# A change to a kernel

A Trainium2 kernel in Tile. Each change is traced through the code before it is run; then its result is given, and at the end why.

## The inputs

From the reference program:

~~~python
D_MODEL = 1024
BATCH = 1
SEQ = 2048
DEPTH = 1
GRID_W = 64
CTX_LEN = 256
HEAD_DIM = 64
D_MIX = D_MODEL
A_WIDTH = D_MIX // 4
B_WIDTH = 3 * D_MIX // 8
C_WIDTH = D_MIX - A_WIDTH - B_WIDTH
A_BLOCKS = A_WIDTH // HEAD_DIM
B_HEADS = B_WIDTH // HEAD_DIM
C_HEADS = C_WIDTH // HEAD_DIM
CONV_W = 4
CONV_PAD_LEFT = 2
LRU_C = 8.0
GLA_RANK = 16
GLA_TAU = 16.0
CHUNK = 64
D_FF = 4 * D_MODEL
POS_BASE = 10000.0
EPS = 1e-6
SPLIT_SIZES = [A_WIDTH] * 2 + [B_WIDTH] * 4 + [GLA_RANK] + [C_WIDTH] * 4 + [C_HEADS] * 4
D_IN = sum(SPLIT_SIZES)
kernel_name = "hybrid_rglru_gla_mlstm_dit"
_drawn_inputs = setup_inputs
def setup_inputs(seed: int = 0) -> dict:
    key = jax.random.key(seed)
    ks = jax.random.split(key, 24)
    def nrm(k, shape, s):
        return s * jax.random.normal(k, shape, jnp.float32)
    x = nrm(ks[0], (BATCH, SEQ, D_MODEL), 1.0)
    c = nrm(ks[1], (BATCH, D_MODEL), 1.0)
    ctx = nrm(ks[2], (BATCH, CTX_LEN, D_MODEL), 1.0)
    c_ctx = nrm(ks[3], (D_MODEL,), 1.0)
    ada_w = nrm(ks[4], (DEPTH, D_MODEL, 6 * D_MODEL), D_MODEL ** -0.5)
    ada_b = nrm(ks[5], (DEPTH, 6 * D_MODEL), 0.01)
    norm1_g = 1.0 + nrm(ks[6], (DEPTH, D_MODEL), 0.02)
    norm2_g = 1.0 + nrm(ks[7], (DEPTH, D_MODEL), 0.02)
    w_in = nrm(ks[8], (DEPTH, D_MODEL, D_IN), D_MODEL ** -0.5)
    conv_w = nrm(ks[9], (DEPTH, CONV_W, A_WIDTH), CONV_W ** -0.5)
    conv_b = nrm(ks[10], (DEPTH, A_WIDTH), 0.01)
    lru_gate_w = nrm(ks[11], (DEPTH, 2, 2, A_BLOCKS, HEAD_DIM, HEAD_DIM), HEAD_DIM ** -0.5)
    lru_gate_b = nrm(ks[12], (DEPTH, 2, 2, A_WIDTH), 0.01)
    p = jax.random.uniform(ks[13], (DEPTH, 2, A_WIDTH), jnp.float32, 0.9, 0.999)
    lru_lambda = jnp.log(p) - jnp.log1p(-p)
    gla_w2 = nrm(ks[14], (DEPTH, 2, GLA_RANK, B_WIDTH), GLA_RANK ** -0.5)
    gla_b2 = 2.0 + nrm(ks[15], (DEPTH, 2, B_WIDTH), 0.1)
    i_bias = nrm(ks[16], (DEPTH, 2, C_HEADS), 0.1)
    f_bias = jnp.linspace(3.0, 6.0, C_HEADS, dtype=jnp.float32) + nrm(ks[17], (DEPTH, 2, C_HEADS), 0.1)
    mlstm_gate_b = jnp.stack([i_bias, f_bias], axis=2)
    head_norm_g = 1.0 + nrm(ks[18], (DEPTH, D_MIX), 0.02)
    w_out = nrm(ks[19], (DEPTH, D_MIX, D_MODEL), D_MIX ** -0.5)
    mlp_w1 = nrm(ks[20], (DEPTH, D_MODEL, D_FF), D_MODEL ** -0.5)
    mlp_w2 = nrm(ks[21], (DEPTH, D_FF, D_MODEL), D_FF ** -0.5)
    final_g = 1.0 + nrm(ks[22], (D_MODEL,), 0.02)
    return {"x": x, "c": c, "ctx": ctx, "c_ctx": c_ctx, "ada_w": ada_w, "ada_b": ada_b,
            "norm1_g": norm1_g, "norm2_g": norm2_g, "w_in": w_in, "conv_w": conv_w, "conv_b": conv_b,
            "lru_gate_w": lru_gate_w, "lru_gate_b": lru_gate_b, "lru_lambda": lru_lambda,
            "gla_w2": gla_w2, "gla_b2": gla_b2, "mlstm_gate_b": mlstm_gate_b, "head_norm_g": head_norm_g,
            "w_out": w_out, "mlp_w1": mlp_w1, "mlp_w2": mlp_w2, "final_g": final_g}
def setup_inputs(seed=0):
    import zlib
    import numpy as np
    out = dict(_drawn_inputs(seed))
    spreads = {}
    factors = {'ada_b': 2.709,
     'norm1_g': 3.212,
     'norm2_g': 11.104,
     'conv_b': 8.0,
     'lru_gate_b': 51.105,
     'head_norm_g': 22.028,
     'final_g': 8.161}
    for name, (base, spread) in spreads.items():
        noise = np.random.default_rng([zlib.crc32(name.encode()), seed]).standard_normal(out[name].shape)
        drawn = base * np.exp(spread * noise) if base else spread * noise
        out[name] = __import__('jax').numpy.asarray(drawn.astype(out[name].dtype))
    for name, factor in factors.items():
        out[name] = (out[name] * factor).astype(out[name].dtype)
    return out
~~~

## The kernel

This version passes the check below. Parts that the changes do not touch are left out, as marked.

~~~python
import math
from collections import deque
from contextlib import ExitStack
import numpy as np
import concourse.bass as bass
import concourse.tile as tile
from concourse import mybir
from concourse._compat import with_exitstack
F32 = mybir.dt.float32
F32R = mybir.dt.float32r
I32 = mybir.dt.int32
AF = mybir.ActivationFunctionType
# ... lines 13 to 16 left out
P = 128
# ... lines 18 to 20 left out
CTX = 256
T = SEQ + CTX
FF = 4096
EPS = 1e-6
PRI = 4000
# ... lines 26 to 33 left out
NCH = T // P
# ... lines 35 to 56 left out
class Filler:
    def __init__(self):
        self.gens, self.done, self.late, self.debt, self.left = deque(), set(), [], 0.0, 0.0
    def add(self, name, gen, amount):
        self.gens.append((name, gen))
        self.left += amount
# ... lines 63 to 90 left out
def body(ctx: ExitStack, tc: tile.TileContext, I, out, dbg=None, stage=99):
# ... lines 92 to 96 left out
    psst = ExitStack()
# ... lines 98 to 106 left out
    with tc.high_priority(2 * PRI):
        nc.sync.dma_start(ident, I["ident"])
    nc.scalar.preload_act_table_set("natural_log_exp_and_others")
    def spool(stack, name, side="right", bufs=1):
        return stack.enter_context(tc.tile_pool(name=name, bufs=bufs, side=side, reuse_waits="tile"))
    def psum(stack, name):
        return stack.enter_context(tc.tile_pool(name=name, bufs=1, space=PSUM, reuse_waits="tile"))
# ... lines 114 to 118 left out
    hlat = ExitStack()
    hp = spool(hlat, "hp", "left")
    for g in (1, 2, 3):
        alloc_h(hp, g)
    wstack = ExitStack()
    wp = spool(wstack, "wp")
    evs = ExitStack()
    ev = spool(evs, "ev")
    hctx = ExitStack()
    alloc_h(spool(hctx, "hp0"), 0)
    p0 = ExitStack()
    sm = spool(p0, "sm")
    nrm = spool(p0, "nrm")
    adst = ExitStack()
    adp = spool(adst, "adp")
    cr = sm.tile([2 * KC, P], F32, name="cr")
    with tc.high_priority(2 * PRI):
# ... lines 136 to 163 left out
    for i, (nm, ap) in enumerate(srcs):
        n = ap.shape[0]
        with tc.high_priority(PRI + 1000):
# ... lines 167 to 189 left out
    with tc.high_priority(PRI + 1200):
        nc.sync.dma_start(posc, I["pos_c"])
    def add_pos(pool, posc, i, xt, bufs=2):
        prow = pool.tile([P, 512], F32, name="prow", bufs=bufs)
        for hf in range(2):
# ... lines 195 to 212 left out
    tiles = [(g, j) for g in range(5) for j in range(GRP[g][1] // P)]
    xts = {}
    NA = 4
    for t_ in tiles[:NA]:
        with tc.high_priority(PRI + 1000):
            xts[t_] = norm_in(*t_)
    pm0 = psum(adst, "pm0")
    mps = [pm0.tile([P, 512], F32, name=f"m{i}") for i in range(4)]
    for k in range(KC):
        for j in range(4):
            i = 4 * k + j
            with tc.high_priority(PRI + 1500):
# ... lines 225 to 241 left out
    adst.close()
    alloc_h(spool(hlat, "hp4", "left"), 4)
# ... lines 244 to 251 left out
    def load_half(src, pieces, cols, hf, pool=None, early=False):
        with tc.high_priority(PRI if early else PRIW):
            raw = evt().rearrange("p (k c) -> p k c", c=P) if early and cols == P else wp.tile([P, 4, P], F32, name="wraw", bufs=2)
            if cols < P:
                nc.vector.memset(raw, 0.0)
            for c0, dst, n in pieces:
                nc.sync.dma_start(raw[:, :, dst:dst + n],
                                  src[512 * hf:512 * hf + 512, c0:c0 + n].rearrange("(k p) c -> p k c", p=P))
            hi = (pool or wp).tile([P, 4, P], F32R, name="whi", bufs=1 if pool else 3)
            lo = (pool or wp).tile([P, 4, P], F32R, name="wlo", bufs=1 if pool else 3)
            (nc.vector.tensor_copy if early else nc.scalar.copy)(hi, raw)
            (nc.vector if early else nc.gpsimd).tensor_tensor(lo, raw, hi.bitcast(F32), op=ALU.subtract)
        return hi, lo
    fil = Filler()
    ALLG, LATG = range(5), range(1, 5)
    cnt = [0]
    evmode = ["both"]
    def evt():
        return ev.tile([P, 512], F32, name="evt", bufs=3)
    def evac_copy(dst, src, scale=1.0):
        cnt[0] += 1
        if evmode[0] == "act" or (evmode[0] == "both" and cnt[0] % 2):
            nc.scalar.activation(dst, src, AF.Copy, scale=scale)
            return nc.scalar
        nc.vector.tensor_scalar(dst, src, scale, None, op0=ALU.mult)
# ... lines 277 to 283 left out
    def to_dram_tok(dsts):
        def f(g, n, acc):
            t = evt()
            evac_copy(t[:, 0:n], acc[:, 0:n])
            def late():
# ... lines 289 to 292 left out
                with tc.high_priority(PRI):
                    q = evac_copy(t2[:, 0:n], tp[:, 0:n])
                    q.dma_start(dsts(g).rearrange("(t p) c -> p t c", p=P), t2[:, 0:n].rearrange("p (t c) -> p t c", c=P))
            fil.late.append(late)
        return f
    def products(g, evac, w, between=None, pri=300):
        n = GRP[g][1]
        acc = pp()
        for k in range(KC):
# ... lines 302 to 305 left out
            hi, lo = w[k // 4][0][:, k % 4, :], w[k // 4][1][:, k % 4, :]
            nc.tensor.matmul(acc[:, 0:n], hi, hTh[g][:, k, :], start=k == 0, stop=False)
            nc.tensor.matmul(acc[:, 0:n], hi, hTl[g][:, k, :], start=False, stop=False)
            nc.tensor.matmul(acc[:, 0:n], lo, hTh[g][:, k, :], start=False, stop=k == KC - 1)
            if k % 2:
                yield n * 6 / 2400
        with tc.high_priority(pri):
# ... lines 313 to 315 left out
        if (name, hf) not in wnext:
            wnext[name, hf] = load_half(w_in, *blocks[name], hf)
    def project(name, pieces, groups, evac, cols=P):
        blocks[name] = (pieces, cols)
        order.append(name)
        def gen():
            for hf in range(2):
                half(name, hf)
            w = [wnext.pop((name, hf)) for hf in range(2)]
# ... lines 325 to 330 left out
        fil.add(name, gen(), sum(GRP[g][1] for g in groups) / 100)
    def dgrp(nm, shape_of, groups, dt=F32):
        return {g: dram.tile(shape_of(GRP[g][1]), dt, name=f"{nm}_{g}") for g in groups}
# ... lines 334 to 350 left out
    for j, (d, q) in enumerate([(0, 0), (1, 0), (0, 1), (1, 1)]):
# ... lines 352 to 358 left out
    w0 = spool(p0, "w0")
# ... lines 360 to 365 left out
        for hf in range(2):
# ... lines 367 to 379 left out
    for i, (g, j) in enumerate(tiles):
        if NA <= i + 2 < len(tiles):
            xts[tiles[i + 2]] = norm_in(*tiles[i + 2])
        modulate(g, j, xts.pop((g, j)))
# ... lines 384 to 388 left out
    p0.close()
# ... lines 390 to 432 left out
    def mix_a():
        st = ExitStack()
        ap = spool(st, "mxa")
# ... lines 436 to 452 left out
        def conv(b, groups):
            for g in groups:
                t0, n = GRP[g]
                lo, hi = (0, CTX) if g == 0 else (CTX, T)
                a0, a1 = max(lo, t0 - 2), min(hi, t0 + n + 1)
# ... lines 458 to 473 left out
        def gates(b, it):
            work = []
            with tc.issue_after(last[0].ins):
                for d in range(2):
# ... lines 478 to 483 left out
                    t = ap.tile([P, 512], F32, name="at", bufs=2)
# ... lines 485 to 490 left out
                    work.append((d, g, n, r, i, t))
# ... lines 492 to 498 left out
        def scans(b, work):
            res = []
            for d, g, n, r, i, t in work:
# ... lines 502 to 517 left out
                if g in seen:
                    ys = y[b][:, t0 - CTX:t0 - CTX + n]
                    nc.gpsimd.tensor_tensor(h, ys, h, op=ALU.add)
                    res.append((g, h))
# ... lines 522 to 535 left out
        seq = [(b, it) for b in range(2) for it in range(5)]
        pend = None
        for i, (b, it) in enumerate(seq):
# ... lines 539 to 547 left out
            if pend:
                emit_y(*pend)
            pend = (b, scans(b, work))
            fil.run(FA / 2)
        emit_y(*pend)
        st.close()
# ... lines 554 to 557 left out
    evmode[0] = "both"
    with tc.issue_after(last.ins):
        pre = nc.scalar.preload_act_table_set("natural_log_exp_and_others")
    aft = ExitStack()
# ... lines 562 to 568 left out
    def mod2():
        st = ExitStack()
        mp = spool(st, "md2")
        pm = psum(st, "pmm")
        ones = mp.tile([P, 2], F32, name="ones")
# ... lines 574 to 576 left out
        for jc in range(9):
# ... lines 578 to 581 left out
            if jc < 8:
                acc = mp.tile([P, 512], F32, name="macc", bufs=2)
                for k in range(KC):
                    aw = mp.tile([P, 512], F32, name="maw", bufs=3)
# ... lines 586 to 596 left out
        gr = mp.tile([32, P], F32, name="gr")
# ... lines 598 to 600 left out
        st.close()
    cst = ExitStack()
    cc = spool(cst, "mxc0")
# ... lines 604 to 608 left out
    def c_gates():
        aD = dram.tile([12, NCH], F32, name="aD")
        st = ExitStack()
        rp = spool(st, "mxr")
# ... lines 613 to 617 left out
        def columns(gs, nch, rows):
            for s0 in range(0, nch, 2):
                tp = trt()
                for s in range(2):
                    for q, t_ in enumerate(rows):
                        o = (s * 4 + q) * 38
                        nc.tensor.transpose(tp[:, o:o + 38], t_[0:38, (s0 + s) * P:(s0 + s + 1) * P], ident[0:38, 0:38])
# ... lines 625 to 628 left out
        for it in range(5):
# ... lines 630 to 660 left out
            mp, rl = rt("rmp", 4), rt("rrl", 4)
            nc.gpsimd.memset(mp, 0.0)
            nc.gpsimd.memset(rl, 0.0)
            if it:
                nc.vector.tensor_copy(mp[0:6, 0:1], pmx[0:6, :])
                nc.vector.tensor_copy(mp[32:38, nch - 1:nch], pmx[32:38, :])
            nc.vector.tensor_copy(mp[0:6, 1:nch], m[0:6, P - 1:n - 1:P])
            nc.vector.tensor_copy(mp[32:38, 0:nch - 1], m[32:38, P:n:P])
# ... lines 669 to 671 left out
            def ch(t_):
                return t_[a, 0:n].rearrange("p (c l) -> p c l", l=P)
            ei, ee = rt("rei"), rt("ree")
            nc.vector.tensor_tensor(ch(ei), ch(r), mp[a, 0:nch].unsqueeze(2).to_broadcast([38, nch, P]), op=ALU.add)
# ... lines 676 to 686 left out
        for hl in range(2):
            for d in range(2):
                nc.sync.dma_start(abc[64 * hl:64 * hl + 64, :, d, :],
                                  aD[6 * d:6 * d + 6, :].rearrange("(p h) c -> h p c", h=2)[hl:hl + 1].to_broadcast([64, 3, NCH]))
        st.close()
    m2, cg = mod2(), c_gates()
    act = {m2: 5.0, cg: 11.0}
    while act:
        for gen in list(act):
            try:
                next(gen)
            except StopIteration:
                act.pop(gen)
            fil.run(act.get(gen, 0.0) if len(act) > 1 else 8.0)
    def mix_c():
        st = ExitStack()
        cp = spool(st, "mxc")
        pm = psum(st, "pmc")
        qz = [cp.tile([P, 6, P], F32, name=f"qz{i}") for i in range(2)]
        for t_ in qz:
            nc.gpsimd.memset(t_, 0.0)
# ... lines 708 to 725 left out
        def upd_s(c, d, kb, v3, s_old, s_new):
            u = pm.tile([P, 512], F32, name="o2", bufs=1)
            for h in range(6):
                p, hl = h // 2, h % 2
                nc.tensor.matmul(u[64 * hl:64 * hl + 64, p * 65:p * 65 + 65], kb[:, h, :], v3[:, h, :])
# ... lines 731 to 738 left out
        pend = None
        for c in [1, 0] + list(range(NCH - 1, 2, -1)) + [None]:
# ... lines 741 to 747 left out
            if pend:
                c_, kb_, v_ = pend
# ... lines 750 to 754 left out
            pend = nxt
# ... lines 756 to 765 left out
        def head(c):
            g, o, k3, v3 = load_kv(c)
            q6 = qz[c % 2]
            for hl in range(2):
                hs = slice(64 * hl, 64 * hl + 64)
                nc.sync.dma_start(q6[hs, hl::2, :], qcD[g][:, hs, o:o + P].rearrange("b p t -> p b t"))
            ys = cp.tile([P, 3, P], F32, name="yc", bufs=2)
            cur[c] = (g, o, k3, v3, q6, ys)
        def scores(c, p):
# ... lines 775 to 783 left out
            for hl in range(2):
                for d in range(2):
                    nc.vector.scalar_tensor_tensor(w[:, hl, d, :], rb[:, hl, d, :], TM[:, c, 0, 2 * p + hl, d:d + 1],
# ... lines 787 to 791 left out
        def carried(c, p, states):
            q6 = cur[c][4]
            o2 = pm.tile([P, 512], F32, name="o2", bufs=1)
            for hl in range(2):
                nc.tensor.matmul(o2[:, hl * 130:hl * 130 + 130], q6[:, 2 * p + hl, :], states[:, p, :, :])
# ... lines 797 to 801 left out
        def outputs(c, p, w, nm, hd):
            g, o, k3, v3, q6, ys = cur[c]
            o1 = pm.tile([P, 512], F32, name="o1", bufs=1)
            for hl in range(2):
                for d in range(2):
                    nc.tensor.matmul(o1[:, (hl * 2 + d) * 65:(hl * 2 + d) * 65 + 65], w[:, hl, d, :], v3[:, 2 * p + hl, :])
# ... lines 808 to 816 left out
            if p == 2:
                nc.sync.dma_start(yD[g][o:o + P, 640:1024], ys.rearrange("p a b -> p (a b)"))
                cur.pop(c)
        seq = [(c, p) for c in range(2, NCH) for p in range(3)]
        states = {2: s_fw}
        nc.sync.dma_start(s_fw[:, :, 1, :], csD[2])
        ws = {0: scores(*seq[0])}
        fil.run(2)
        nms = {0: carried(*seq[0], states[2])}
        kb = None
        for i, (c, p) in enumerate(seq):
            if i + 1 < len(seq):
                ws[i + 1] = scores(*seq[i + 1])
# ... lines 830 to 838 left out
            w = ws.pop(i)
            outputs(c, p, w, *nms.pop(i))
            if i + 1 < len(seq):
                c1, p1 = seq[i + 1]
                nms[i + 1] = carried(c1, p1, states[c1])
            fil.run(FC / 2)
        st.close()
        cst.close()
# ... lines 847 to 849 left out
    evmode[0] = "both"
# ... lines 851 to 854 left out
    hctx.close()
    def mix_b(between):
        st = ExitStack()
        w2s = spool(st, "mxb1").tile([96, 6, P], F32R, name="w2s")
        st2 = ExitStack()
        wt = spool(st2, "mxb0")
# ... lines 861 to 873 left out
        st2.close()
        pm = psum(st, "pmb")
        bp = spool(st, "mxb")
# ... lines 877 to 887 left out
        def bt(nm, bufs=2):
            return bp.tile([P, 512], F32, name=nm, bufs=bufs)
        heads = {}
        def decay(hh, g):
            p, hl = hh // 2, hh % 2
# ... lines 893 to 904 left out
            for d in range(2):
                nc.sync.dma_start(k[64 * d:64 * d + 64, 0:n], kbD[g][p, 64 * hl:64 * hl + 64, :])
# ... lines 907 to 919 left out
            if g:
                q = bt("bq", 3)
                for d in range(2):
                    nc.sync.dma_start(q[64 * d:64 * d + 64, 0:n], qbD[g][p, 64 * hl:64 * hl + 64, :])
# ... lines 924 to 930 left out
        def keys_t(g, k):
# ... lines 932 to 936 left out
            with tc.high_priority(PRIK):
# ... lines 938 to 949 left out
        def chain(hh):
            A, B, U = heads.pop(hh)
# ... lines 952 to 967 left out
        seq = [(hh, g) for hh in range(6) for g in range(5)]
# ... lines 969 to 971 left out
        LAST = len(seq) + AHEAD + 1
        for i in range(LAST):
            if i < len(seq):
                hh, g = seq[i]
# ... lines 976 to 980 left out
            if 0 <= i2 < len(seq):
                kts[i2] = keys_t(seq[i2][1], kv[i2][0])
            fil.share(FB1, 2 * (LAST - i))
            i3 = i - AHEAD - 1
            if 0 <= i3:
                hh, g = seq[i3]
                chunk_u(hh, g, kts.pop(i3), kv.pop(i3)[1])
                if g == 4:
                    for _ in steps:
# ... lines 990 to 993 left out
        for _ in steps:
            pass
        qz = [bp.tile([P, 2, 512], F32, name="bx", bufs=3) for _ in range(3)]
        for t_ in qz:
            nc.gpsimd.memset(t_, 0.0)
        def scores(i, p, g, hl):
            hh = 2 * p + hl
# ... lines 1001 to 1020 left out
        def outputs(o, v, hl, q, s, w):
            for j in range(4):
                js = slice(j * P, (j + 1) * P)
                os_ = slice(j * P + 64 * hl, j * P + 64 * hl + 64)
                nc.tensor.matmul(o[:, os_], w[:, js], v[:, j, 64 * hl:64 * hl + 64], start=True, stop=False)
                nc.tensor.matmul(o[:, os_], q[:, js], s[:, j, :], start=False, stop=True)
        seq = [(p, g, hl) for g in LATG for p in range(3) for hl in range(2)]
        work = {}
        o = v = None
        for i in range(-2, len(seq)):
            if i + 2 < len(seq):
                work[i + 2] = scores(i + 2, *seq[i + 2])
# ... lines 1033 to 1035 left out
            p, g, hl = seq[i]
            if hl == 0:
# ... lines 1038 to 1041 left out
            outputs(o, v, hl, *work.pop(i))
            if hl == 1:
# ... lines 1044 to 1046 left out
        st.close()
    x2D = [dram.tile([P, D], F32, name=f"x2_{i}") for i in range(16)]
    xnD = [dram.tile([P, D], F32, name=f"xn_{i}") for i in range(16)]
    wost, hst = ExitStack(), ExitStack()
# ... lines 1051 to 1053 left out
    def load_wo():
        hlat.close()
        pool = spool(wost, "wo", "left")
        wo["h"] = woh = pool.tile([P, KC, D], F32R, name="woh")
        wo["l"] = wol = pool.tile([P, KC, D], F32R, name="wol")
        wo["op"] = op_ = spool(wost, "op", "left")
        for nh in range(2):
# ... lines 1061 to 1063 left out
            for k in range(KC):
                raw = op_.tile([P, 512], F32, name="yg", bufs=3)
                nc.sync.dma_start(raw, I["w_out"][0][k * P:(k + 1) * P, ns])
                nc.vector.scalar_tensor_tensor(raw, raw, pcol("hn", k), g1b, op0=ALU.mult, op1=ALU.mult)
                nc.scalar.copy(woh[:, k, ns], raw)
                (nc.vector if k % 3 == 2 else nc.gpsimd).tensor_tensor(wol[:, k, ns], raw, woh[:, k, ns].bitcast(F32), op=ALU.subtract)
# ... lines 1070 to 1072 left out
    def y_in(i):
        op_ = wo["op"]
        g, j = 1 + i // 4, i % 4
        ga = [op_.tile([P, 4, P], F32, name="ga", bufs=3) for _ in range(2)]
        for hf in range(2):
# ... lines 1078 to 1102 left out
    def w_out(i, nh):
        _, _, yh, yl = yts[i]
# ... lines 1105 to 1119 left out
    def x_out(i):
        x2 = x2s.pop(i)
        yts.pop(i)
# ... lines 1123 to 1141 left out
    def combine(b11, t1, t2, b21, b22, t3, t4, eng):
        eng[0].tensor_tensor(t3, b22, t1, op=ALU.subtract)
        eng[1].tensor_tensor(t1, t1, b11, op=ALU.subtract)
        eng[2].tensor_tensor(t2, b22, t1, op=ALU.subtract)
        eng[3].tensor_tensor(t4, b21, t2, op=ALU.subtract)
    def h2_tile(pool, new_ps, i, hf, xo):
        t_ = slice((i % 4) * P, (i % 4) * P + P)
# ... lines 1149 to 1151 left out
        dst = TL[SLOT[hf, i // 4]]
        modulate2(lambda k: dst[:, k, t_], tp, hf)
        if i >= 4 and hf:
            combine(*[TL[j][:, :, t_] for j in range(7)], [nc.vector, nc.gpsimd, nc.vector, nc.gpsimd])
    def tr2():
        return pp().rearrange("p (k t) -> p k t", t=P)
    ready = [0]
    def until(i):
        while ready[0] <= i:
            yield None
    def out_proj():
        yield from until(0)
        while "pos" not in wo:
            yield None
        y_in(0)
        y_in(1)
        for _ in range(WLAG):
            yield None
        for hf in range(2):
            y_t(0, hf)
        built = 0
        for i in range(16):
            xn = None
            if hp2 and built <= min(7, i - 2):
                xn = wo["op"].tile([P, D], F32, name="xn", bufs=1)
                nc.sync.dma_start(xn, xnD[built])
            for nh in range(2):
                yield from w_out(i, nh)
                if nh == 0 and i + 2 < 16:
                    yield from until(i + 2)
                    y_in(i + 2)
                if i + 1 < 16:
                    y_t(i + 1, nh)
                if xn is not None:
                    h2_tile(wo["op"], tr2, built, nh, xn)
            if xn is not None:
                built += 1
            x_out(i)
        for i in range(built, 8):
            xn = wo["op"].tile([P, D], F32, name="xn", bufs=1)
            nc.sync.dma_start(xn, xnD[i])
            for hf in range(2):
                h2_tile(wo["op"], tr2, i, hf, xn)
    wgen, wload = out_proj(), load_wo()
    def between_b(i):
        ready[0] = 4 * max(0, (i - WREADY) // 6 + 1)
        if fil.gens:
            fil.run(FB2)
            return
        fil.flush()
        for _ in zip(range(WOC), wload):
            pass
        us = FW
        while us > 0:
            c = next(wgen)
            if c is None:
                return
            us -= c
    mix_b(between_b)
    while fil.gens:
        fil.step()
    fil.flush()
    for _ in wload:
        pass
    evs.close()
    if "yB" in dbg:
        for g in LATG:
            nc.sync.dma_start(dbg["yB"][512 * (g - 1):512 * g, :], yD[g][:, 256:640])
    ready[0] = 16
    pst = ExitStack()
    pso = psum(pst, "pso")
    def tr2():
        return pso.tile([P, 4, P], F32, name="tr2", bufs=4)
    hp2.append(spool(hst, "hp2"))
    alloc_t()
    w1, w2 = I["mlp_w1"][0], I["mlp_w2"][0]
    w1v = w1.rearrange("(h k p) f -> h p k f", h=2, p=P)
    NQ = FF // 256
    wsp = {}
    def sub(eng, o, a, b):
# ... lines 1232 to 1260 stand in the diff
            nc.sync.dma_start(dbg["x2"][i * P:(i + 1) * P, :], x2D[i])
    TD = [dram.tile([P, 4, 512], F32, name=f"TD{i}") for i in range(7)]
    uD = [[dram.tile([P, 4, NQ, P], F32, name=f"uD{i}_{h}") for h in range(2)] for i in range(7)]
    tst, mst, rst_, pst2 = ExitStack(), ExitStack(), ExitStack(), ExitStack()
    thp = spool(tst, "thp", "left")
    T2 = {}
    def alloc_t2(i):
        T2[i] = [thp.tile([P, 4, 512], F32R, name=f"t{c}{i}") for c in "hl"]
# ... lines 1269 to 1279 stand in the diff
        g = nc.gpsimd
        add(g, f1, f21, f22)
        sub(g, f2, f1, f11)
        sub(g, f21, f11, f21)
        sub(g, f4, f12, f2)
        return [f11, f1, f2, f12, f4, f21, f22]
    def product(acc, w, i, first):
        hi, lo = w
        for k in range(4):
            nc.tensor.matmul(acc, hi[:, k, :], T2[i][0][:, k, :], start=first and k == 0, stop=False, skip_group_check=True)
            nc.tensor.matmul(acc, hi[:, k, :], T2[i][1][:, k, :], start=False, stop=False, skip_group_check=True)
            nc.tensor.matmul(acc, lo[:, k, :], T2[i][0][:, k, :], start=False, stop=k == 3, skip_group_check=True)
    def zt():
        return mp.tile([P, 512], F32, name="uz", bufs=8)
    def store(i, q, t_):
        nc.sync.dma_start(uD[i][q // NQ][:, :, q % NQ, :], t_.rearrange("p (t l) -> p t l", l=P))
    def second_half():
        steps = [(m, hf, j) for m in range(4) for hf in range(2) for j in range(2)]
        xs = {}
        def load(n):
            if n < len(steps):
                m, hf, j = steps[n]
                xs[n] = sp2.tile([P, 512], F32, name="xn2", bufs=3)
                nc.sync.dma_start(xs[n], xnD[8 + 4 * j + m][:, 512 * hf:512 * hf + 512])
        load(0)
        load(1)
        b = {}
        for n, (m, hf, j) in enumerate(steps):
            yield
            load(n + 2)
            xo = xs.pop(n)
            tp = trt().rearrange("p (k t) -> p k t", t=P)
            for k in range(4):
                nc.tensor.transpose(tp[:, k, :], xo[:, k * P:(k + 1) * P], ident)
            b[hf, j] = y = sp2.tile([P, 4, P], F32, name="hy2", bufs=7)
            modulate2(lambda k: y[:, k, :], tp, hf)
            if hf and j:
                t3, t2, t4 = [sp2.tile([P, 4, P], F32, name="hy2", bufs=7) for _ in range(3)]
                ts = [b[0, 0], b[0, 1], t2, b[1, 0], b[1, 1], t3, t4]
                combine(*ts, [nc.vector] * 4)
# ... lines 1320 to 1338 stand in the diff
    def read_ahead():
        if todo:
            i, k = todo.pop(0)
            t_ = sp2.tile([P, 2, 512], F32, name="st", bufs=6)
            nc.sync.dma_start(t_, TD[i][:, k:k + 2, :])
            ahead.append(t_)
    def prod(q, i):
        b = "xzyxzyy"[i]
        if i < 3:
            accs[q, b] = pp() if b == "x" else psm.tile([P, 512], F32, name="acc" + b, bufs=2)
        acc = accs[q, b]
        product(acc, wsp.pop((q, i)), i, i < 3)
        if q == NQ - 1:
            alloc_t2(i)
            for k in range(4):
                split_t(i, k, ahead[0][:, k % 2, :])
                if k % 2:
                    ahead.popleft()
                    read_ahead()
        return acc
    tmp = {}
    def after(q, i, acc):
        if i == 0:
            tmp[q] = t1 = wp.tile([P, 4, P], F32, name="wraw", bufs=2).rearrange("p k c -> p (k c)")
            nc.scalar.copy(t1, acc)
        elif i == 1:
            tmp[q, 5] = t5 = mp.tile([P, 512], F32, name="tz", bufs=4)
            nc.scalar.copy(t5, acc)
        elif i == 2:
            tmp[q, 2] = u2 = mp.tile([P, 512], F32, name="tz", bufs=4)
            add(nc.vector, u2, acc, tmp[q])
        elif i == 3:
            tmp[q, 11] = z = zt()
            nc.scalar.activation(z, acc, AF.Relu)
            nc.scalar.activation(z, z, AF.Square)
            store(0, q, z)
        elif i == 4:
            tmp[q, 12] = z = zt()
            add(nc.vector, z, acc, tmp.pop((q, 2)))
            nc.vector.scalar_tensor_tensor(z, z, 0.0, z, op0=ALU.max, op1=ALU.mult)
        elif i == 5:
            u3 = mp.tile([P, 512], F32, name="tz", bufs=4)
            add(nc.vector, u3, acc, tmp[q])
            tmp[q, 22] = z = zt()
            add(nc.gpsimd, z, u3, tmp.pop((q, 5)))
            nc.scalar.activation(z, z, AF.Relu)
            nc.scalar.activation(z, z, AF.Square)
            store(6, q, z)
        else:
            z21 = zt()
            add(nc.vector, z21, acc, tmp.pop(q))
            nc.scalar.activation(z21, z21, AF.Relu)
            nc.scalar.activation(z21, z21, AF.Square)
            store(3, q, z21)
            u11, u12, u22 = [tmp.pop((q, c)) for c in (11, 12, 22)]
            s1, s2, s4 = zt(), zt(), zt()
            add(nc.vector, s1, u12, u22)
            store(1, q, s1)
            sub(nc.vector, s2, s1, u11)
            store(2, q, s2)
            sub(nc.vector, u12, u11, u12)
            store(5, q, u12)
            sub(nc.vector, s4, z21, s2)
            store(4, q, s4)
    w2v = w2.rearrange("(q two p) d -> two p q d", two=2, p=P)
    B6 = dram.tile([P, NQ, 512], F32, name="B6")
    PR = [("p1", 0, [(0, 0)]), ("p2", 3, [(1, 0)]), ("p6", 2, [(1, 1), (0, 1), (0, 0)]), ("p7", 5, [(1, 1), (0, 1)]),
          ("p4", 6, [None, (1, 0)]), ("p5", 1, [(0, 1), (0, 0)]), ("p3", 4, [(1, 1)])]
    SIGN = [None, ALU.subtract, ALU.add]
    chunks = [(pr, kh) for pr in PR for kh in range(2)]
    def load_b(c, new, new_raw, halves=range(2)):
        (nm, _, blocks), kh = chunks[c]
        res = []
        for half in halves:
            q0 = 8 * kh + 4 * half
            hi, lo = new(half)
            for p_ in (0, 2):
                rs = []
                for n, bl in enumerate(blocks):
                    rs.append(new_raw())
                    qs = slice(q0 + p_, q0 + p_ + 2)
                    src = w2v[bl[0]][:, qs, 512 * bl[1]:512 * bl[1] + 512] if bl else B6[:, qs, :]
                    nc.sync.dma_start(rs[n], src)
                    if n:
                        nc.vector.tensor_tensor(rs[0], rs[0], rs[n], op=SIGN[n])
                if nm == "p6":
                    nc.sync.dma_start(B6[:, q0 + p_:q0 + p_ + 2, :], rs[0])
                h, l = hi[:, p_:p_ + 2, :], lo[:, p_:p_ + 2, :]
                nc.scalar.copy(h, rs[0])
                sub(nc.vector, l, rs[0], h.bitcast(F32))
            res.append((hi, lo))
        return res
    def load_a(c, t, r_):
        (_, ai, _), kh = chunks[c]
        nc.sync.dma_start(r_, uD[ai][t // 4][:, t % 4, 8 * kh:8 * kh + 8, :])
        return r_
    def split_a(t, r_, hi, lo):
        nc.scalar.copy(hi, r_)
        sub(nc.gpsimd if t % 2 else nc.vector, lo, r_, hi.bitcast(F32))
        return hi, lo
    Bt, At, Ar = {0: []}, {}, {}
    def early(i):
        def t2(j):
            return [thp.tile([P, 4, 512], F32R, name=f"t{c}{j}") for c in "hl"]
        def st():
# ... lines 1444 to 1465 stand in the diff
            next(sec, None)
        if (q, i) == (NQ - 4, 1):
            for _ in sec:
                pass
            pst2.close()
            sp2 = spool(pst2, "sp3", "left")
            for _ in range(6):
                read_ahead()
        if q == 2 * NQ - 1:
            early(i)
    pst2.close()
    mst.close()
    rst_.close()
    wstack.close()
    psst.close()
    fst, fst2 = ExitStack(), ExitStack()
    yp = spool(fst, "yacc")
    apool = spool(fst, "aw2")
    bodd = spool(fst, "bw2")
    psf = psum(fst, "psf")
    U = [yp.tile([P, 512], F32, name=f"yu{t}") for t in range(8)]
# ... lines 1487 to 1493 stand in the diff
                      lambda: bodd.tile([P, 2, 512], F32, name="braw", bufs=4))
    def final(i, y0, y1):
        xr = fp.tile([P, D], F32, name="xr", bufs=2)
        nc.sync.dma_start(xr, x2D[i])
        ss = fp.tile([P, 2], F32, name="fss", bufs=2)
        for nh, y in enumerate((y0, y1)):
            ns = slice(512 * nh, 512 * nh + 512)
            nc.vector.tensor_tensor(y, y, g2b[:, ns], op=ALU.mult)
            nc.vector.tensor_tensor(y, y, xr[:, ns], op=ALU.add)
            nc.scalar.activation(xr[:, ns], y, AF.Square, accum_out=ss[:, nh:nh + 1])
        nc.vector.tensor_tensor(ss[:, 0:1], ss[:, 0:1], ss[:, 1:2], op=ALU.add)
        rs, r1 = rstd_of(fp, ss[:, 0:1], 1, D, "nf")
        nc.vector.tensor_tensor(rs, rs, r1, op=ALU.mult)
        for nh, y in enumerate((y0, y1)):
            ns = slice(512 * nh, 512 * nh + 512)
            nc.vector.scalar_tensor_tensor(y, y, rs, fgb[:, ns], op0=ALU.mult, op1=ALU.mult)
            nc.sync.dma_start(out[i * P:(i + 1) * P, ns], y)
    def evac(nm, kh, t, acc):
        v = nc.vector
        u_ = U[t]
        if nm != "p1":
            v_, a_, b_ = V[t], C11[t], C21[t]
        i = 8 * (t // 4) + t % 4
        if nm == "p1":
            if kh == 0:
                nc.scalar.copy(u_, acc)
            else:
                add(v, u_, acc, u_)
        elif nm == "p2":
            add(v, a_, acc, a_ if kh else u_)
        elif nm == "p6":
            add(v, u_, acc, u_)
        elif nm == "p7":
            add(v, v_, acc, v_ if kh else u_)
        elif nm == "p4":
            sub(v, b_, b_ if kh else v_, acc)
        elif nm == "p5":
            add(v, u_, acc, u_)
            add(v, v_, acc, v_)
            if kh:
                final(i + 4, b_, v_)
        else:
            add(v, u_, acc, u_)
            if kh:
# ... lines 1538 to 1546 stand in the diff
        (nm, _, _), kh = chunks[c]
        ah, al = At.pop(n)
        acc = psf.tile([P, 512], F32, name="yps", bufs=7)
        for p_ in range(8):
            bh, bl = [x_[:, p_ % 4, :] for x_ in Bt[c][p_ // 4]]
            nc.tensor.matmul(acc, ah[:, p_, :], bh, start=p_ == 0, stop=False)
            nc.tensor.matmul(acc, ah[:, p_, :], bl, start=False, stop=False)
            nc.tensor.matmul(acc, al[:, p_, :], bh, start=False, stop=p_ == 7)
        if c == 0 and t == 7:
            tst.close()
            beven = spool(fst2, "bw2e", "left")
            V, C11, C21 = [[beven.tile([P, 512], F32, name=f"y{c_}{t_}") for t_ in range(8)] for c_ in "vab"]
            fp = spool(fst2, "fp", "left")
            g2b = fp.tile([P, D], F32, name="g2b")
            fgb = fp.tile([P, D], F32, name="fgb")
            nc.sync.dma_start(g2b, gRow[1:2, :].to_broadcast([P, D]))
            nc.sync.dma_start(fgb, I["final_g"].rearrange("(o n) -> o n", o=1).to_broadcast([P, D]))
        evac(nm, kh, t, acc)
        if t == 7:
            Bt.pop(c)
    fst2.close()
    fst.close()
    aft.close()
_INS = ["x", "c", "ctx", "c_ctx", "ada_w", "ada_b", "norm1_g", "norm2_g", "w_in", "conv_w", "conv_b", "lru_gate_w",
        "lru_gate_b", "lru_lambda", "gla_w2", "gla_b2", "mlstm_gate_b", "head_norm_g", "w_out", "mlp_w1", "mlp_w2",
        "final_g"]
def kernel(**inputs):
    import concourse.bacc as _bacc
    from concourse.bass_utils import run_bass_kernel_spmd as _run
    nc = _bacc.Bacc("TRN2", target_bir_lowering=False, num_devices=1)
    arrays, I = {}, {}
    for name, a in [(n, inputs[n]) for n in _INS] + list(consts().items()):
        a = np.ascontiguousarray(a)
        arrays[f"in_{name}_dram"] = a
        I[name] = nc.dram_tensor(f"in_{name}_dram", a.shape, mybir.dt.from_np(a.dtype), kind="ExternalInput").ap()
    out = nc.dram_tensor("out_0_dram", (1, SEQ, D), F32, kind="ExternalOutput").ap()
    with tile.TileContext(nc) as tc:
        body(tc, I, out[0])
    r = _run(nc, [arrays], core_ids=[0])
    return r.results[0]["out_0_dram"]
~~~

## The check

Each version is built for the chip and then run in the instruction-level simulator with its race detector on. The run must end, and the outputs must be finite and agree with the reference within bounds. A version can fail by a data race, a semaphore race, a deadlock, NaN or inf, wrong values, a read of memory that it has not written, or a refusal by the build. The simulator fills memory that was never written with NaN and refuses most reads of bytes that still belong to an earlier tile. Tile gives a tile its slot at its first write; tiles of one tag take their slots in the order in which the code first writes them, while other ready work may be reordered; a deadlock over slots is found when the kernel is built.

## Change 1, to the kernel above

~~~diff
--- before.py
+++ after.py
@@ -1232,29 +1232,31 @@
         eng.tensor_tensor(o, a, b, op=ALU.subtract)
     def add(eng, o, a, b):
         eng.tensor_tensor(o, a, b, op=ALU.add)
-    def split_w(w, eng=None):
+    def split_w(w):
         hi = wp.tile([P, 4, P], F32R, name="whi", bufs=3)
         lo = wp.tile([P, 4, P], F32R, name="wlo", bufs=3)
         nc.scalar.copy(hi, w)
-        sub(eng or nc.vector, lo, w, hi.bitcast(F32))
+        sub(nc.vector, lo, w, hi.bitcast(F32))
         return hi, lo
     def first_weights():
-        pool = spool(est, "w1e")
-        wa = pool.tile([P, 4, 256], F32, name="wae")
-        wb = pool.tile([P, 4, P], F32, name="wbe")
-        nc.sync.dma_start(wa, w1v[0][:, :, 0:256])
-        nc.sync.dma_start(wb, w1v[1][:, :, P:256])
+        pool = spool(hst, "w1e")
+        wa, wb = [pool.tile([P, 4, 256], F32, name=f"we{hf}") for hf in range(2)]
+        for hf, t_ in enumerate((wa, wb)):
+            nc.sync.dma_start(t_, w1v[hf][:, :, 0:256])
+        f11, f21, f12, f22 = wa[:, :, 0:P], wa[:, :, P:256], wb[:, :, 0:P], wb[:, :, P:256]
         f1, f2 = [wp.tile([P, 4, P], F32, name="wraw", bufs=2) for _ in range(2)]
-        add(nc.gpsimd, f1, wa[:, :, P:256], wb)
-        sub(nc.gpsimd, f2, f1, wa[:, :, 0:P])
-        for i, w in enumerate((wa[:, :, 0:P], f1, f2)):
-            wsp[0, i] = split_w(w, nc.gpsimd)
-    est = ExitStack()
-    first_weights()
+        g = nc.gpsimd
+        add(g, f1, f21, f22)
+        sub(g, f2, f1, f11)
+        sub(g, f21, f11, f21)
+        for i, w in enumerate((f11, f1, f2)):
+            wsp[0, i] = split_w(w)
+        sub(g, f11, f12, f2)
+        return [f11, f1, f2, f12, f11, f21, f22]
+    raw = {0: first_weights()}
     for _ in wgen:
         pass
     pst.close()
-    est.close()
     wost.close()
     if "x2" in dbg:
         for i in range(16):
@@ -1269,11 +1271,10 @@
     def split_t(i, k, src):
         h, l = [t_[:, k, :] for t_ in T2[i]]
         nc.scalar.copy(h, src)
-        sub(nc.gpsimd if k == 3 else nc.vector, l, src, h.bitcast(F32))
+        sub(nc.vector, l, src, h.bitcast(F32))
     def load_w(q):
-        pool = mp if q % 2 else wA
         f1, f2, f4 = [wA.tile([P, 4, P], F32, name="ws", bufs=5) for _ in range(3)]
-        wa, wb = [pool.tile([P, 4, 256], F32, name="wab", bufs=2) for _ in range(2)]
+        wa, wb = [mp.tile([P, 4, 256], F32, name=f"wab{q % 2}", bufs=2) for _ in range(2)]
         for hf, t_ in enumerate((wa, wb)):
             nc.sync.dma_start(t_, w1v[hf][:, :, 256 * (q % NQ):256 * (q % NQ) + 256])
         f11, f21, f12, f22 = wa[:, :, 0:P], wa[:, :, P:256], wb[:, :, 0:P], wb[:, :, P:256]
@@ -1320,19 +1321,20 @@
                 for i, t_ in enumerate(ts):
                     nc.sync.dma_start(TD[i][:, :, m * P:(m + 1) * P], t_)
     sec = second_half()
-    raw = {}
     for i in (2, 3, 4, 5, 0, 1, 6):
         alloc_t2(i)
     wA = spool(mst, "w1a", "left")
     psm = psum(mst, "psm")
-    with tc.high_priority(PRI):
-        raw[0] = load_w(0)
     for i in range(7):
         for k in range(4):
             split_t(i, k, TL[i][:, k, :])
+        if i < 4:
+            with tc.high_priority(100):
+                wsp[0, i + 3] = split_w(raw[0][i + 3])
     hst.close()
     mp = spool(rst_, "mlp1")
-    raw[1] = load_w(1)
+    with tc.high_priority(PRI):
+        raw[1] = load_w(1)
     sp2 = spool(pst2, "sp2", "left")
     accs = {}
     ahead, todo = deque(), [(i, k) for i in range(7) for k in (0, 2)]
@@ -1444,22 +1446,23 @@
             return sp2.tile([P, 2, 512], F32, name="st", bufs=6)
         if i < 2:
             Bt[0] += load_b(0, lambda half: t2(half), st, [i])
-        elif i < 4:
+        elif i < 6:
             r_ = load_a(0, i - 2, st().rearrange("p a b -> p (a b)").rearrange("p (q l) -> p q l", l=P))
             hl = [t_.rearrange("p a b -> p (a b)")[:, 0:D].rearrange("p (q l) -> p q l", l=P) for t_ in t2(i)]
-            At[i - 2] = split_a(i - 2, r_, *hl)
-    seq = [(0, 0)]
-    for q in range(2 * NQ):
-        seq += [(q, i) for i in range(1, 6)]
-        if q + 1 < 2 * NQ:
-            seq.append((q + 1, 0))
-        seq.append((q, 6))
-    pend = [(q, i) for q, i in seq if (q, i) not in wsp]
+            with tc.high_priority(100):
+                At[i - 2] = split_a(i - 2, r_, *hl)
+    def both(q):
+        return [(q + j, i) for i in range(7) for j in range(2)]
+    def single(q0, q1):
+        s = [(q0, 0)]
+        for q in range(q0, q1):
+            s += [(q, i) for i in range(1, 6)] + ([(q + 1, 0)] if q + 1 < q1 else []) + [(q, 6)]
+        return s
+    seq = [(j, i) for j in range(2) for i in range(3)] + both(0)[6:] + single(2, NQ - 2) + both(NQ - 2) + both(NQ) + single(NQ + 2, 2 * NQ)
     for n, (q, i) in enumerate(seq):
         after(q, i, prod(q, i))
-        if pend:
-            wsp[pend[0]] = split_w(raw[pend[0][0]][pend[0][1]])
-            pend.pop(0)
+        if n + 3 < len(seq) and seq[n + 3] not in wsp:
+            wsp[seq[n + 3]] = split_w(raw[seq[n + 3][0]][seq[n + 3][1]])
         if i == 1 and q + 2 < 2 * NQ:
             raw[q + 2] = load_w(q + 2)
         if 0 < q < NQ and i in (2, 4):
@@ -1487,7 +1490,8 @@
     def new_ar(c, t):
         return load_a(c, t, apool.tile([P, 8, P], F32, name="ar", bufs=3))
     def new_at(t, r_):
-        return split_a(t, r_, *[apool.tile([P, 8, P], F32R, name=f"a{c}", bufs=2) for c in "hl"])
+        with tc.high_priority(150):
+            return split_a(t, r_, *[apool.tile([P, 8, P], F32R, name=f"a{c}", bufs=2) for c in "hl"])
     def new_bt(c):
         pool = bodd if c % 2 else beven
         return load_b(c, lambda half: [pool.tile([P, 4, 512], F32R, name=f"b{c_}", bufs=2) for c_ in "hl"],
@@ -1538,9 +1542,9 @@
                 final(i, a_, u_)
     aseq = [(c, t) for c in range(len(chunks)) for t in range(8)]
     for n, (c, t) in enumerate(aseq):
-        if 2 <= n + 2 < len(aseq):
+        if 4 <= n + 2 < len(aseq):
             Ar[n + 2] = new_ar(*aseq[n + 2])
-        if 2 <= n + 1 < len(aseq):
+        if 4 <= n + 1 < len(aseq):
             At[n + 1] = new_at(aseq[n + 1][1], Ar.pop(n + 1))
         if t == 0 and c + 1 < len(chunks):
             Bt[c + 1] = new_bt(c + 1)
~~~

### Trace

1. Hunks in order.
 - `split_w` loses its engine argument, so every `lo` comes from VectorE.
 - `first_weights` opens "w1e" on `hst` with two [P,4,256] tiles, builds all seven factors, and keeps them as `raw[0]`.
 - `est` disappears.
 - `split_t` uses VectorE only.
 - `load_w` takes `wab0`/`wab1` from `mp`, bufs=2 each.
 - `raw[0] = load_w(0)` goes. Splits of (0,3) to (0,6) are placed inside the `split_t` loop, and `raw[1]` gets priority.
 - `early` also prepares A tiles 2 and 3.
 - `seq` gains pairs through `both`, and weights are split three products ahead.
 - `new_at` gets priority.
 - The final loop skips tiles 2 and 3.

2. Algebra of `first_weights`. `f1=f21+f22`, `f2=f1-f11`, `f21=f11-f21`, splits of f11, f1, f2, then `sub(g, f11, f12, f2)`. `load_w` has f4 = f12-f2. The returned fourth and fifth entries are `f12, f11`, so index 4 is f4 stored in f11's bytes. f11's readers (f2, f21, the split at index 0) all precede the overwrite in the code, and Tile orders that WAR. Entry 0 of `raw[0]` is stale, but only `raw[0][i + 3]` is read. The factors are right, and the operands are SBUF, which GpSimd may access.

3. Lifetime. Does "w1e" outlive its readers? The last `split_w(raw[0][6])` stands in the loop before `hst.close()`. On the right side w1e lies above hp2 and both leave together, so nesting holds.

4. Space. With hp2 alive, the old wA held ws 5×2 KiB = 10 plus wab 2×4 = 8, or 18 KiB. The new wA holds 10 and w1e holds 8, also 18. In the MLP phase the old wA plus mp was 18 + (16+8+8) = 50 KiB. The new figure is 10 + (16+8+16) = 50. During the rest of `out_proj` the sum grows by 2 KiB (w1e 6 to 8). The full size of `op` is in left-out lines, so that total cannot be formed.

5. Weight slots at the start. `whi`/`wlo` have three slots, held by (0,0), (0,1), (0,2). Code order of first writes then continues (0,3), (0,4), (0,5), (0,6), (1,0), (1,1)... The products are written (0,0), (0,1), (0,2), (1,0), (1,1), (1,2), (0,3). Does (1,0) wait for a slot that only a later product frees? Yes: the freed slots go to (0,3), (0,4), (0,5), and (0,6) stands before (1,0). In strict code order on TensorE that would be a cycle.

6. Correction to the strict-order reading: ready work may be reordered, so the dependencies decide.
 - `prod(0,3)` needs its weights, T2[3] and accumulator x of q=0, evacuated by `nc.scalar.copy(t1, acc)`. None needs (1,0).
 - It can run and frees a slot for (0,6).
 - `prod(0,4)` needs only t5's copy of z, and frees a slot for (1,0).
 - `prod(0,5)` needs u2 to have read y, and frees a slot for (1,1).

 Then (0,6) holds one slot while two circulate.

7. Can (0,6) be stuck for ever? It must follow `add(nc.vector, u3, acc, tmp[q])`, which takes a `tz` slot. Order on `tz`: t5_0, u2_0, t5_1, u2_1, u3_0, with four slots. u3_0 needs u2_0 released by z12_0. On `uz` the order is z11_0, z11_1, z12_0, so (1,3) must run. Its weights follow (1,2) on the two circulating slots, fed by (1,0) and (1,1). All of these can run, so u3_0 is written and (0,6) follows. No edge returns to (0,6).

8. `uz`, eight slots, in a pair such as (14,15). z11, z12 and z22 of both make six; z21 and s1 of q=14 fill eight. s2 needs a ninth. z22 of q=14 is last read by `add(nc.vector, s1, u12, u22)` plus its store, so it frees a slot from the free pool without s2. s4 follows once s1 or u11 have been freed. No tile waits on itself.

9. `tz` and `wraw` in pairs. t5 and u2 for both fill four; u3 comes after z12 popped u2. `wraw` holds t1 for both, exactly two, released at i=6 before the next pair's i=0. At q=0, f1 and f2 occupy both slots until their splits and `sub(g, f11, f12, f2)`, none of which needs t1.

10. PSUM. `accz` and `accy` have two buffers each, and a pair needs two of each. Two x accumulators are live from i=0 to i=3; `pp`'s buffer count is left out. Four banks are psm's. Each accumulator fills one bank, so the `start` that clears a whole bank, as the Trainium skill states for `first_mm`, touches no other group.

11. `ws`, five slots. raw[1] takes three and raw[2] two; f4_2 waits for f1_1, freed by the split of (1,1), which step 6 reaches. For (14,15), f4_15 waits for f1_14, split at (14,1), before (15,4) is needed. `wab1` for raw[3] waits on (1,0), (1,3), (1,5), (1,6), all split before (3,0).

12. Lookahead. (14,0) is split at (13,4), raw[14] loaded at (12,1). (15,0) is split at (13,5), raw[15] loaded at (13,1). (16,0) is split at (15,5), raw[16] loaded at (14,1). (2,0) is split at (1,5), raw[2] loaded at n=1. Every key exists. `(NQ - 4, 1)` = (12,1) lies in `single(2, 14)`.

13. T2 swap. `if q == NQ - 1` fires at (15,i); in `both(14)` the product (14,i) precedes it, and (16,i) comes later. So the old half serves q≤15 and the new half q≥16.

14. `early`. For i=4 and 5 at q=31, T2[4] and T2[5] have had their last product, and `t2(i)` takes their slots by the same tags. `load_a(0, 2)` and `(0, 3)` read `uD[0][0]`, stored for q<8 long before. In the last loop n=2 sets `Ar[4]` and n=3 makes `At[4]`, so no key is missing or overwritten. `tst.close()` comes at t==7, after At[0..3] were used.

15. Forecast. The riskiest new access is the early split of (0,3) to (0,6) into three slots; it is closed by `prod(0,3)` depending only on q=0's accumulator, so it may overtake (1,0). Residual risk lies in that reordering, the hidden `pp` count and the 2 KiB in `out_proj`. A pass is expected; a deadlock would be the most likely alternative.

Verdict before the run: it passes the check (chance of passing: 77 in 100).

### Result

The version deadlocked.

~~~text
DeadlockException: Deadlock detected!
Tile whi_13864 (needed by I-13866, InstTensorCopy from kernel.py::1238) is waiting for a slot of tag 'whi' (without tag= or offset=, a tile's tag is its name) of pool 'wp' (bufs=3); all of that tag's slots are held by whi_13828, whi_13840, whi_13852.
Tile wab1_14017 (needed by I-14019, InstDMACopy from kernel.py::1279) is waiting for a slot of tag 'wab1' (without tag= or offset=, a tile's tag is its name) of pool 'mlp1' (bufs=2); all of that tag's slots are held by wab1_13900, wab1_13901.
Tile wab0_14277 (needed by I-14279, InstDMACopy from kernel.py::1279) is waiting for a slot of tag 'wab0' (without tag= or offset=, a tile's tag is its name) of pool 'mlp1' (bufs=2); all of that tag's slots are held by wab0_13953, wab0_13954.
Tile ws_13952 (needed by I-13960, InstTensorTensor from kernel.py::1232) is waiting for a slot of tag 'ws' (without tag= or offset=, a tile's tag is its name) of pool 'w1a' (bufs=5); all of that tag's slots are held by ws_13897, ws_13898, ws_13899, ws_13950, ws_13951.
If the tiles on a line above must be live at the same time, raise bufs= for their tag or give some of them another tag.
  line 1587, in kernel: with tile.TileContext(nc) as tc:
~~~

## Trying a fix

Step 5 already found this fault. Counted by the numbers, `whi_13828`, `whi_13840` and `whi_13852` are the early splits (0,3) to (0,5), and `whi_13864` is (0,6). Products (1,0) to (1,2) precede (0,3) in `seq`. The waits on `wab1`, `wab0` and `ws` follow.

~~~diff
--- before.py
+++ after.py
@@ -1459,5 +1459,5 @@
             s += [(q, i) for i in range(1, 6)] + ([(q + 1, 0)] if q + 1 < q1 else []) + [(q, 6)]
         return s
-    seq = [(j, i) for j in range(2) for i in range(3)] + both(0)[6:] + single(2, NQ - 2) + both(NQ - 2) + both(NQ) + single(NQ + 2, 2 * NQ)
+    seq = single(0, NQ - 2) + both(NQ - 2) + both(NQ) + single(NQ + 2, 2 * NQ)
     for n, (q, i) in enumerate(seq):
         after(q, i, prod(q, i))
~~~

Products (0,3), (0,4) and (0,5) now precede (1,0), so even strict order frees three slots for (0,6), (1,0) and (1,1). Later splits follow product order closely. No bytes are added. The pairs around NQ remain: they need two `pp` banks, likely present, and fit `uz`, `tz` and `wraw` by count. A later fault there, hidden by this early stop, is the main risk. Chance of passing: 82 in 100.

The patched version passed the check.

The run confirms the patched order in the simulator's check; it was not run on a chip. It does not show separately why (0,3) could not overtake (1,0). The patch cures the fault: products consume the early splits (0,3) to (0,5) first. It gives up the opening pairs of q=0 and q=1, and keeps those around NQ, where splits follow product order. That two `pp` banks exist was a guess at left-out lines.

## Why change 1 failed

The deciding rule is that tiles of one tag are first written in the order in which the code writes them. The `split_t` loop puts four `whi` tiles ahead of the one for (1,0), on three slots, while `seq` put (1,0) ahead of the product that frees the first of them. The message names no product; that matmuls kept their written order is inferred. Before the change, `pend` was taken from `seq` itself.

On a chip. The build stops while the instructions are being ordered, so no program exists and nothing reaches a chip.

The trace in hindsight. Step 5 wrote out the right cycle. Step 6 then dismissed it: "ready work may be reordered, so the dependencies decide". That turned a permission to reorder into a promise that (0,3) would overtake (1,0). No printed line supports the promise, and the result contradicts it.

Step 7 and the line of step 15 that calls the risk closed rest on the same promise and fall with it. So does step 11, where it lets f4_2 be freed by the split of (1,1) "which step 6 reaches" and takes the splits that free `wab1` as done. Step 15 was right to name a deadlock as the likeliest alternative.

The patched version changes only `seq` and passes, so the order of the products against the early splits was what mattered.

The recounted totals of step 4 (18 against 18, 50 against 50 KiB) and the key lookups of step 12 stand.

To carry over. When a change prefetches tiles of a rotating tag or reorders their consumers, compare the first-write order with the written order of the consuming matmuls. If as many tiles as the tag has slots, or more, are written ahead of one that is consumed before all of them, and the matmuls keep their written order, treat it as a deadlock, and do not count on a later matmul overtaking to break it.
